# A change to a kernel

A Trainium2 kernel in raw Bass. Each change is traced through the code before it is run; then its result is given, and at the end why.

## The inputs

From the reference program:

~~~python
D_MODEL = 1024
BATCH = 1
SEQ = 256
DEPTH = 2
DEC_BATCH = 8
DEC_SEQ = 8
PAST_LEN = 2048
PAGE_SIZE = 128
N_A_LAYERS = DEPTH // 2
N_B_LAYERS = DEPTH - N_A_LAYERS
FFN_DIM = 2816
GDN_HEADS = 8
GDN_DK = 128
GDN_DV = 128
GDN_QK_DIM = GDN_HEADS * GDN_DK
GDN_V_DIM = GDN_HEADS * GDN_DV
GDN_CONV_DIM = 2 * GDN_QK_DIM + GDN_V_DIM
GDN_IN_DIM = GDN_CONV_DIM + GDN_V_DIM + 2 * GDN_HEADS
CONV_W = 4
GDN_CHUNK = 64
MLA_HEADS = 8
Q_LORA = 512
KV_LORA = 256
NOPE_DIM = 128
ROPE_DIM = 64
V_HEAD_DIM = 128
QK_HEAD_DIM = NOPE_DIM + ROPE_DIM
ROPE_THETA = 10000.0
Q_BLOCK = 128
EPS = 1e-6
kernel_name = "yoco_gdn_mla_macaron_decode_step"
~~~

The reference program's inputs, by name, type and shape:

~~~text
x_prompt: float32 [1, 256, 1024]
x_sample: float32 [8, 8, 1024]
state_gdn: float32 [1, 8, 8, 128, 128]
state_conv: float32 [1, 8, 3, 3072]
cache_ckv: float32 [160, 128, 256]
cache_kpe: float32 [160, 128, 64]
page_table: int32 [8, 16]
norm_pre: float32 [2, 3, 1024]
norm_post: float32 [2, 3, 1024]
ffn_in: float32 [2, 2, 1024, 5632]
ffn_out: float32 [2, 2, 2816, 1024]
gdn_w_in: float32 [1, 1024, 4112]
gdn_conv_w: float32 [1, 4, 3072]
gdn_dt_bias: float32 [1, 8]
gdn_a_log: float32 [1, 8]
gdn_norm: float32 [1, 128]
gdn_w_out: float32 [1, 1024, 1024]
mla_kvin_norm: float32 [1024]
mla_w_dkv: float32 [1024, 320]
mla_kv_norm: float32 [256]
mla_w_uk: float32 [256, 1024]
mla_w_uv: float32 [256, 1024]
mla_w_dq: float32 [1, 1024, 512]
mla_q_norm: float32 [1, 512]
mla_w_uq: float32 [1, 512, 1536]
mla_w_o: float32 [1, 1024, 1024]
~~~

## The kernel

This version passes the check below. Parts that the changes do not touch are left out, as marked.

~~~python
from contextlib import ExitStack
import numpy as np
import concourse.bass as bass
from concourse import mybir
from concourse.alu_op_type import AluOpType as ALU
ACT = mybir.ActivationFunctionType
AX = mybir.AxisListType
F32 = mybir.dt.float32
F32R = mybir.dt.float32r
I32 = mybir.dt.int32
P = 128
D_MODEL, SEQ, DEC_B, DEC_S = 1024, 256, 8, 8
FFN_DIM, HEADS, CONV_W = 2816, 8, 4
PAST, PAGE, KV_LORA, ROPE, NOPE, Q_LORA = 2048, 128, 256, 64, 128, 512
NSMP = DEC_B * DEC_S
TOK = SEQ + NSMP
KT = D_MODEL // P
HT = FFN_DIM // P
CHUNK = 16 * P
EPS = 1e-6
SCALE = (NOPE + ROPE) ** -0.5
NPAGES = DEC_B * (PAST // PAGE)
SEQ_PAGES = PAST // PAGE
# ... lines 24 to 30 left out
BASE, NCHUNK = {}, 0
for _name, _n in PARTS:
    BASE[_name] = NCHUNK
# ... lines 34 to 84 left out
def build(nc, io):
    ctx = ExitStack()
    with ctx:
        def sb(name, shape, dt=F32, where=ctx):
            return where.enter_context(nc.sbuf_tensor(name, shape, dt))
        def sem(name):
            return ctx.enter_context(nc.semaphore(name))
        raw = [sb(f"raw{i}", [P, CHUNK]) for i in range(2)]
# ... lines 93 to 112 left out
        ctok = sb("ctok", [P, 3, KV_LORA])
# ... lines 114 to 140 left out
        ctx.enter_context(nc.sbuf_tensor("arena_end", [P, AW], F32))
        psum = ctx.enter_context(nc.psum_tensor("psum", [P, 8, 512], F32))
        bank = [psum[:, i, :] for i in range(8)]
# ... lines 144 to 148 left out
        hi_ready, lo_ready, chunk_done = sem("hi_ready"), sem("lo_ready"), sem("chunk_done")
# ... lines 150 to 160 left out
        def load_chunk(sp, c0, pair=0):
            c = c0 + 2 * pair
            if c0 >= 2:
                sp.wait_ge(lo_ready, c - 1)
            sp.dma_start(raw[c0 % 2][:, :], io["wts"][bass.ds(c, 1), :, :].rearrange("a p n -> p (a n)")) \
              .then_inc(raw_landed[c0 % 2], 16)
        def split_hi(act, c0, pair=0):
            if isinstance(pair, int) and c0 + 2 * pair >= NCHUNK:
                return
            act.wait_ge(raw_landed[c0 % 2], 16 * (c0 // 2 + 1) + 16 * pair)
            if c0 >= 2:
                act.wait_ge(chunk_done, c0 + 2 * pair - 1)
            act.activation(w_hi[c0 % 2][:, :], raw[c0 % 2][:, :], ACT.Copy).then_inc(hi_ready, 1)
        def split_lo(eng, c0, pair=0):
            if isinstance(pair, int) and c0 + 2 * pair >= NCHUNK:
                return
            eng.wait_ge(hi_ready, c0 + 2 * pair + 1)
            eng.wait_ge(lo_ready, c0 + 2 * pair)
            eng.tensor_tensor(w_lo[c0 % 2][:, :], raw[c0 % 2][:, :], w_hi[c0 % 2][:, :].bitcast(F32),
                              ALU.subtract).then_inc(lo_ready, 1)
# ... lines 181 to 193 left out
        def dense_pair(pe, c0, outs0, outs1, first, stat_q):
            pe.wait_ge(hi_ready, c0 + 1)
            pe.wait_ge(lo_ready, c0 + 1)
            def low(k):
                pe.wait_ge(h_lo_ready, first + k + 1)
                for n, o in enumerate(outs0):
                    last = pe.matmul(o, wtile(w_hi, c0, n * KT + k), h_lo[:, k, :], start=False, stop=(k == KT - 1))
                if k == KT - 1:
                    last.then_inc(chunk_done, 1)
                for n, o in enumerate(outs1):
                    pe.matmul(o, wtile(w_hi, c0 + 1, n * KT + k), h_lo[:, k, :], start=False, stop=False)
# ... lines 205 to 278 left out
        def residual_dve(dve, s, pre=None, q=0, c1=None):
            def scale(m):
# ... lines 281 to 284 left out
            def low(m):
                if pre is not None:
                    low_dve(dve, pre[0], m, pre[1])
# ... lines 288 to 341 left out
        def keep_busy(pe, n, b, width=512):
            src = con[:, COFF["level"]:COFF["level"] + width] if width > P else ones[:, 0:width]
            for _ in range(n):
                pe.matmul(bank[b][:, 0:width], ones[:, :], src, start=True, stop=True)
# ... lines 346 to 611 left out
        def gdn_in_dve(dve):
# ... lines 613 to 647 left out
            def front(i, t, c0, pair=0):
                dve.wait_ge(chunk_done, c0 + 2 * pair + 1)
                for n in range(2):
                    b = bank[2 * (c0 % 2) + n]
                    one = pre[:, bass.ds(t + n, 1), :].rearrange("p a n -> p (a n)")
                    dve.tensor_tensor(one[:, 3:3 + SEQ], b[:, 0:SEQ], r_pre[:, 0:SEQ], ALU.mult).then_inc(pre_ready, 1)
# ... lines 654 to 667 left out
            def silu(i, t):
                for n in range(2):
# ... lines 670 to 672 left out
                    dve.tensor_tensor(one[:, 0:SEQ], arena[:, c:c + SEQ], arena[:, e:e + SEQ], ALU.mult).then_inc(qkv_ready, 1)
# ... lines 674 to 691 left out
            for z in range(5):
                if z < 4:
                    dve.wait_ge(chunk_done, BASE["z"] + z + 1)
# ... lines 695 to 703 left out
        def gdn_in_pool(pool):
# ... lines 705 to 710 left out
            pool.tensor_copy(pack[:, :, 0, :], pre[:, :, SEQ:SEQ + 3]).then_inc(packed, 1)
# ... lines 712 to 716 left out
            pool.dma_start(at(A_PRE, G * DEC_B * P), io["s0"][0]).then_inc(s0_landed, 16)
# ... lines 718 to 740 left out
        def qk_act(act, z):
            if z == 1:
                act.wait_ge(stat_done, STATS["qk"])
                act.activation(q_row, bank[4][0:NQK, 0:TOK], ACT.Ln, bias=epsc[0:NQK, :]).then_inc(ln_done, 1)
                act.wait_ge(ln_done, STATS["qk"])
                act.activation(q_row, q_row, ACT.Exp, scale=-0.5).then_inc(qk_r, 1)
        def qk_dve(dve, z):
# ... lines 748 to 754 left out
            else:
                for t in range(8 * (z - 2), 8 * (z - 2) + 8):
                    dve.wait_ge(factor_wide, t + 1)
                    scale = P ** -0.5 if t < HEADS else 1.0
# ... lines 759 to 761 left out
        def core_pe(pe, g):
# ... lines 763 to 860 left out
            for i in range(G):
# ... lines 862 to 865 left out
                last = pe.matmul(so[:, i, 0, :], VB[2][0:NSMP, i, :], U(QM, i, 2), start=False, stop=False,
                                 skip_group_check=True)
# ... lines 868 to 910 left out
        def core_act(act, g):
            for i in range(G):
                act.wait_ge(gr_done, G * g + i + 1)
                act.activation(EG[:, i, :], bank[i][:, 0:TOK], ACT.Exp).then_inc(eg_ready, 1)
            act.wait_ge(dt_diff, 3 * G * (g + 1))
            act.activation(DT[:, :, 0:SEQ], DT[:, :, 0:SEQ], ACT.Exp).then_inc(dt_exp, 1)
            act.activation(DT[0:NSMP, :, SEQ:TOK], DT[0:NSMP, :, SEQ:TOK], ACT.Exp).then_inc(dt_exp, 1)
# ... lines 918 to 934 left out
            act.activation(NW1, e(0, P), ACT.Copy).then_inc(e_act, 1)
            act.wait_ge(e_pe, NE_PE * g + 3)
            act.activation(NQ(g)[:, :, 0, :], e(2, NSMP), ACT.Copy).then_inc(e_act, 1)
            act.wait_ge(e_pe, NE_PE * g + 4)
            act.activation(S1, e(3, P), ACT.Copy).then_inc(e_act, 1)
# ... lines 940 to 943 left out
            act.activation(o_row, bank[7][0:G, 0:TOK], ACT.Ln, scale=1 / P, bias=epsc[0:G, :]).then_inc(ln_done, 1)
            act.wait_ge(ln_done, STATS[f"o{g}"])
            act.activation(o_row, o_row, ACT.Exp, scale=-0.5).then_inc(o_r, 1)
        def core_dve(dve, g):
# ... lines 948 to 979 left out
            dve.tensor_copy(EGL[:, g, :, :], EG[:, :, SEQ - 1:TOK:DEC_S]).then_inc(pad_ready, 1)
        def core_dve2(dve, g):
# ... lines 982 to 1009 left out
            dve.tensor_copy(y[:, hs, P:SEQ], e(1, P)).then_inc(e_dve, 1)
# ... lines 1011 to 1054 left out
        def core_dve_qg(dve, g):
            dve.wait_ge(eg_ready, G * (g + 1))
            dve.wait_ge(tk_done, 3 * (g + 1))
            for i in range(G):
                dve.tensor_tensor(QG1(g)[:, i, :], qkvz[:, G * g + i, P:SEQ], EG[:, i, P:SEQ], ALU.mult).then_inc(qg_ready, 1)
                dve.tensor_tensor(NQ(g)[:, i, 1, :], qkvz[:, G * g + i, SEQ:TOK], EG[:, i, SEQ:TOK], ALU.mult) \
                   .then_inc(qg_ready, 1)
        def core_pool(pool, g):
# ... lines 1063 to 1079 left out
            for i in range(G):
                pool.tensor_tensor(S0[:, i, :, :], S0[:, i, :, :],
                                   EGL[:, g, i, 1:9].unsqueeze(2).to_broadcast([P, DEC_B, P]), ALU.mult).then_inc(s0_decayed, 1)
# ... lines 1083 to 1085 left out
            pool.dma_start(io["sgs"][g], at(A_PRE, G * DEC_B * P)).then_inc(ss_out, 16)
            if g + 1 < NG:
                pool.wait_ge(ss_out, 16 * (g + 1))
                pool.dma_start(at(A_PRE, G * DEC_B * P), io["s0"][g + 1]).then_inc(s0_landed, 16)
# ... lines 1090 to 1092 left out
        def gout_act(act):
# ... lines 1094 to 1096 left out
            for h in range(HEADS):
                act.activation(h_hi[:, h, :], y[:, h, :], ACT.Copy).then_inc(oh_ready, 1)
# ... lines 1099 to 1123 left out
        def next_high(act, m):
            act.activation(h2_hi[:, m, :], x[:, m, :], ACT.Identity, scale=gpre(3)(m)).then_inc(h_hi_ready, 1)
# ... lines 1126 to 1137 left out
        def kv_dve(dve):
# ... lines 1139 to 1143 left out
            dve.wait_ge(chunk_done, c + 1)
            for ct in range(2):
                dve.tensor_tensor(ckvT[:, ct, :], bank[5 + ct][:, 0:TOK], r_pre[:, :], ALU.mult).then_inc(kv_taken, 1)
            dve.wait_ge(chunk_done, c + 2)
            dve.tensor_tensor(kp_raw, bank[7][0:ROPE, 0:TOK], r_pre[0:ROPE, :], ALU.mult).then_inc(kv_taken, 1)
# ... lines 1149 to 1151 left out
            dve.tensor_tensor(kp_c, kp_raw, cc("cos", TOK, ROPE), ALU.mult).then_inc(kv_step, 1)
# ... lines 1153 to 1158 left out
            dve.tensor_tensor(kp_s, bank[5][0:ROPE, 0:TOK], cc("sin", TOK, ROPE), ALU.mult).then_inc(kv_step, 1)
# ... lines 1160 to 1165 left out
        NP = DEC_B // 2
        QP = 4
        NQT = SEQ_PAGES // QP
        NUN = NP * NQT
        HP = PAGE // 2
        PGW = 2 * P + HP
        UW = QP * 2 * PGW
        CW_ = QP * 2 * 2 * P
        NTS = 3
        qlat = marena[:, 0:16 * TOK].rearrange("p (c h t) -> p c h t", c=2, h=HEADS)
        o_ = 16 * TOK
        uoff = [h_plain[:, 0:UW], h_plain[:, UW:2 * UW], marena[:, o_:o_ + UW]]
        slot = [u.rearrange("p (g s n) -> p g s n", g=QP, s=2) for u in uoff]
        qd = marena[:, o_:o_ + 4 * TOK].rearrange("p (t n) -> p t n", t=4)
        o_ += UW
        plain = marena[:, o_:o_ + CW_].rearrange("p (g s c) -> p g s c", g=QP, s=2)
        o_ += CW_
# ... lines 1183 to 1192 stand in the diff
        pst = ssx
        sn = r_post[:, 0:NP * NSMP]
        oacc = [sqx[p][:, 0:KV_LORA] for p in range(NP)]
        ust = lambda i, j: lnv[:, 8 * i + j:8 * i + j + 1]
        nst = lambda j, p=0, n=1: lnv[:, 128 + 4 * j + p:128 + 4 * j + p + n]
        aland = [sem(f"aland{i}") for i in range(NTS)]
        bland = [sem(f"bland{i}") for i in range(NTS)]
        (dq_taken, dq_sq, dq_sum, dq_n, qn_hi, qn_lo, qp_taken, qp_rot, qp_step, qpe_ready, qnh, qnl, uk_done,
         qlat_ready, ctok_t, ctok_ready) = (sem(n) for n in (
             "dq_taken", "dq_sq", "dq_sum", "dq_n", "qn_hi", "qn_lo", "qp_taken", "qp_rot", "qp_step",
             "qpe_ready", "qnope_hi", "qnope_lo", "uk_done", "qlat_ready", "ctok_t", "ctok_ready"))
        (ps_done, ps_masked, ps_max, ps_exp, ps_norm, pt_done, pt_taken, po_done, po_hi, po_lo) = (sem(n) for n in (
            "ps_done", "ps_masked", "ps_max", "ps_exp", "ps_norm", "pt_done", "pt_taken", "po_done", "po_hi", "po_lo"))
        (q_packed, n_scores, n_stat, n_exp, n_tr, n_trt, n_pv, n_acc) = (sem(n) for n in (
            "q_packed", "new_scores", "new_stat", "new_exp", "new_transposed", "new_t_taken", "new_values",
            "new_acc"))
        (s_done, s_mx, s_exp, s_alpha, s_tr, s_trt, c_tr, c_dve, c_act, pv_page, s_l, s_o, s_nrm, s_ot, s_hi, s_lo) = (
            sem(n) for n in ("scores_done", "unit_max", "numerators", "unit_alpha", "num_transposed", "num_t_taken",
                             "page_transposed", "plain_dve", "plain_act", "values_page", "denominator", "values_merged",
                             "out_normed", "out_transposed", "out_hi", "out_lo"))
        qlat0_ready = sem("qlat0_ready")
        uv_done = sem("uv_done")
        PU = [(h, qt) for h in range(HEADS) for qt in range(2)]
        def mla_q_pe(pe):
# ... lines 1217 to 1233 left out
            dense_in(pe, c, 0, 4, 4, [bank[n][:, 0:TOK] for n in range(4)], q_hi, q_lo).then_inc(chunk_done, 1)
            pe.wait_ge(ctok_ready, 3)
            dense_in(pe, c + 1, 0, 4, 4, [bank[4 + n][:, 0:TOK] for n in range(4)], q_hi, q_lo).then_inc(chunk_done, 1)
            pe.wait_ge(qnl, 4)
            dense_in(pe, c + 2, 0, 4, 4, [bank[n][:, 0:TOK] for n in range(4)], q_hi, q_lo).then_inc(chunk_done, 1)
            c = BASE["uk"]
            pe.wait_ge(hi_ready, c + 1)
            pe.wait_ge(lo_ready, c + 1)
            pe.wait_ge(qnl, 8)
            for h in range(HEADS):
# ... lines 1244 to 1247 left out
                for ct in range(2):
                    b = (2 * h + ct + 4) % 8
                    if h >= 4:
                        pe.wait_ge(qlat_ready, 2 * (h - 4) + 2)
# ... lines 1252 to 1260 left out
            last.then_inc(chunk_done, 1)
        def mla_q_act(act):
            c = BASE["dq"]
            for j in range(2):
                split_hi(act, c + 2 + j)
# ... lines 1266 to 1272 left out
            for t in range(4):
                act.wait_ge(dq_n, t + 1)
                act.activation(ol_hi[:, 8 + t, :], qd[:, t, :], ACT.Copy).then_inc(qn_hi, 1)
            c = BASE["uq"]
            for half_ in range(2):
                act.wait_ge(chunk_done, c + 1 + half_)
                for n in range(4):
                    act.activation(ol_hi[:, 4 * half_ + n, :], bank[4 * half_ + n][:, 0:TOK], ACT.Copy).then_inc(qnh, 1)
                split_hi(act, c + 2 + half_)
            act.wait_ge(chunk_done, c + 3)
            for n in range(4):
                act.activation(y[:, n, :], bank[n][:, 0:TOK], ACT.Copy).then_inc(qp_taken, 1)
            split_hi(act, c + 4)
# ... lines 1286 to 1292 stand in the diff
            for j in range(2):
                dve.wait_ge(chunk_done, c + j + 1)
                for n in range(2):
                    dve.tensor_tensor(qd[:, 2 * j + n, :], bank[2 * j + n][:, 0:TOK], r_pre[:, :], ALU.mult) \
                       .then_inc(dq_taken, 1)
                split_lo(dve, c + 2 + j)
                if j == 0:
                    dve.wait_ge(dq_sq, 2)
# ... lines 1301 to 1306 left out
            dve.tensor_copy(ctok[:, 0:2, :], bank[6][:, :].rearrange("p (u c) -> p u c", u=2)).then_inc(ctok_ready, 2)
            dve.tensor_copy(ctok[0:NSMP, 2, :], bank[7][0:NSMP, 0:KV_LORA]).then_inc(ctok_ready, 1)
# ... lines 1309 to 1317 left out
            for half_ in range(2):
                for n in range(4):
                    h = 4 * half_ + n
                    dve.wait_ge(qnh, h + 1)
                    dve.tensor_tensor(ol_lo[:, h, :], bank[h][:, 0:TOK], ol_hi[:, h, :].bitcast(F32), ALU.subtract) \
                       .then_inc(qnl, 1)
                split_lo(dve, c + 2 + half_)
            for n in range(4):
                dve.wait_ge(qp_taken, n + 1)
                dve.tensor_tensor(y[:, 4 + n, :], y[:, n, :], cc("cos", TOK), ALU.mult).then_inc(qp_step, 1)
            for n in range(4):
# ... lines 1329 to 1335 stand in the diff
                else:
                    dve.wait_ge(chunk_done, BASE["uk"] + 1)
                dve.wait_ge(qlat0_ready, h + 1)
                dve.tensor_copy(qlat[:, 1, h, :], bank[(2 * h + 5) % 8][:, 0:TOK]).then_inc(qlat_ready, 2)
                n, q = h // 2, h % 2
# ... lines 1341 to 1348 stand in the diff
            nk, qs = (qt + 1) * P, slice(qt * P, (qt + 1) * P)
            if n >= 1:
                pe.wait_ge(ps_masked, n + n // 2)
            o = bank[PS_BANK][:, 0:nk]
            pe.matmul(o, qlat[:, 0, h, qs], ckvT[:, 0, 0:nk], start=True, stop=False)
            pe.matmul(o, qlat[:, 1, h, qs], ckvT[:, 1, 0:nk], start=False, stop=False)
            pe.matmul(o, qpe[:, h, qs], kpeT[:, 0:nk], start=False, stop=True).then_inc(ps_done, 1)
        def p_numerators_pe(pe, m):
# ... lines 1357 to 1372 stand in the diff
                    last = pe.matmul(bank[PO_BANK][:, ct * P:(ct + 1) * P], ctok[:, kt, ct * P:(ct + 1) * P],
                                     pt_[m % 2][:, kt, :], start=(kt == 0), stop=(kt == qt))
            last.then_inc(po_done, 1)
        def p_exp_act(act, n):
            nk = (PU[n][1] + 1) * P
            act.wait_ge(ps_max, 2 * n + 2)
            act.activation(ps_[n % 4][:, 0:nk], ps_[n % 4][:, 0:nk], ACT.Exp, scale=SCALE,
                           bias=pst[:, 4 * n + 1:4 * n + 2], accum_out=pst[:, 4 * n + 2:4 * n + 3]).then_inc(ps_exp, 1)
        def p_transposed_act(act, m):
            qt = PU[m][1]
            act.wait_ge(pt_done, m + 1)
            if m >= 2:
                act.wait_ge(po_done, m - 1)
            act.activation(pt_[m % 2][:, 0:qt + 1, :],
                           bank[PP_BANK][:, 0:(qt + 1) * P].rearrange("p (k q) -> p k q", k=qt + 1), ACT.Copy) \
               .then_inc(pt_taken, 1)
        def p_high_act(act, m):
            h, qt = PU[m]
            act.wait_ge(po_done, m + 1)
            act.activation(ol_hi[:, 2 * h:2 * h + 2, qt * P:(qt + 1) * P],
                           bank[PO_BANK][:, 0:2 * P].rearrange("p (c q) -> p c q", c=2), ACT.Copy).then_inc(po_hi, 1)
        def p_mask_dve(dve, n):
            h, qt = PU[n]
            nk = (qt + 1) * P
            dve.wait_ge(ps_done, n + 1)
            if n >= 4:
                dve.wait_ge(pt_done, n - 3)
            dst, src = ps_[n % 4], bank[PS_BANK]
            if qt:
                dve.tensor_copy(dst[:, 0:P], src[:, 0:P]).then_inc(ps_masked, 1)
            dve.tensor_tensor(dst[:, nk - P:nk], src[:, nk - P:nk], cc("causal", P), ALU.add).then_inc(ps_masked, 1)
            dve.wait_ge(ps_masked, n + 1 + (n + 1) // 2)
            dve.tensor_reduce(pst[:, 4 * n:4 * n + 1], dst[:, 0:nk], AX.X, ALU.max).then_inc(ps_max, 1)
            dve.wait_ge(ps_max, 2 * n + 1)
            dve.tensor_scalar(pst[:, 4 * n + 1:4 * n + 2], pst[:, 4 * n:4 * n + 1], -SCALE, None, ALU.mult) \
               .then_inc(ps_max, 1)
        def p_norm_dve(dve, m):
            nk = (PU[m][1] + 1) * P
            dve.wait_ge(ps_exp, m + 1)
            dve.reciprocal(pst[:, 4 * m + 3:4 * m + 4], pst[:, 4 * m + 2:4 * m + 3]).then_inc(ps_norm, 1)
            dve.wait_ge(ps_norm, 2 * m + 1)
            dve.tensor_scalar(ps_[m % 4][:, 0:nk], ps_[m % 4][:, 0:nk], pst[:, 4 * m + 3:4 * m + 4], None, ALU.mult) \
               .then_inc(ps_norm, 1)
        def p_low_dve(dve, m):
            h, qt = PU[m]
            dve.wait_ge(po_hi, m + 1)
            dve.tensor_tensor(ol_lo[:, 2 * h:2 * h + 2, qt * P:(qt + 1) * P],
                              bank[PO_BANK][:, 0:2 * P].rearrange("p (c q) -> p c q", c=2),
                              ol_hi[:, 2 * h:2 * h + 2, qt * P:(qt + 1) * P].bitcast(F32), ALU.subtract).then_inc(po_lo, 1)
        def new_scores_pe(pe):
            pe.wait_ge(q_packed, 4)
            ks = slice(SEQ, TOK)
            for p in range(NP):
                o = bank[V_BANK][:, p * NSMP:(p + 1) * NSMP]
                pe.matmul(o, qpk[:, 0, p, :], ckvT[:, 0, ks], start=True, stop=False)
# ... lines 1428 to 1443 stand in the diff
            act.wait_ge(n_stat, 3)
            for p in range(NP):
                act.activation(sn[:, p * NSMP:(p + 1) * NSMP], sn[:, p * NSMP:(p + 1) * NSMP], ACT.Exp, scale=SCALE,
# ... lines 1447 to 1453 stand in the diff
            dve.wait_ge(n_scores, 1)
            dve.tensor_tensor(sn, bank[V_BANK][:, 0:NP * NSMP], cc("smask", NP * NSMP), ALU.add).then_inc(n_stat, 1)
            dve.wait_ge(n_stat, 1)
            dve.tensor_reduce(nst(0, 0, NP), sn.rearrange("p (b k) -> p b k", b=NP), AX.X, ALU.max).then_inc(n_stat, 1)
            dve.wait_ge(n_stat, 2)
# ... lines 1459 to 1467 stand in the diff
            pe.wait_ge(aland[i % NTS], 16 * QP * (i // NTS + 1))
# ... lines 1469 to 1487 stand in the diff
            for g in range(QP):
                last = pe.transpose(bank[T_BANK][:, g * P:(g + 1) * P], pbuf[i % 2][:, g * P:(g + 1) * P], ident)
            last.then_inc(s_tr, 1)
        def page_plain_pe(pe, i, g):
            if g == 0:
                pe.wait_ge(c_dve, 2 * i) if i else None
                if i and i % NQT == 1 and i > NQT:
                    pe.wait_ge(s_lo, 2 * (i // NQT))
            elif g == 1:
                pe.wait_ge(c_act, 2 * i) if i else None
            elif g == 2:
                pe.wait_ge(c_dve, 2 * i + 1)
            else:
                pe.wait_ge(c_act, 2 * i + 1)
            for s in range(2):
                for w in range(2):
                    o = (2 * s + w) * P
                    last = pe.transpose(bank[C_BANK[g % 2]][:, o:o + P], slot[i % NTS][:, g, s, w * P:(w + 1) * P], ident)
            last.then_inc(c_tr, 1)
        def values_pe(pe, i):
            pe.wait_ge(s_trt, i + 1)
            pe.wait_ge(c_dve, 2 * (i + 1))
            pe.wait_ge(c_act, 2 * (i + 1))
            pe.wait_ge(s_o, i) if i else pe.wait_ge(n_acc, NP)
            for g in range(QP):
                for s in range(2):
                    rows = slice(s * NSMP, (s + 1) * NSMP)
                    last = pe.matmul(bank[V_BANK][rows, 0:KV_LORA], pts[:, g, rows], plain[:, g, s, :],
                                     start=(g == 0), stop=(g == QP - 1))
                last.then_inc(pv_page, 1)
        def outputs_pe(pe, p):
            pe.wait_ge(s_nrm, 2 * (p + 1))
            pe.wait_ge(c_dve, min(2 * NUN, 2 * (NQT * (p + 1) + 1)))
            for ct in range(2):
# ... lines 1522 to 1567 stand in the diff
                if i:
                    act.wait_ge(pv_page, QP * (i - 1) + g + 1)
                act.activation(plain[:, g, :, :], bank[C_BANK[g % 2]][:, :].rearrange("p (s c) -> p s c", s=2), ACT.Copy) \
                   .then_inc(c_act, 1)
            def high(p):
                act.wait_ge(s_ot, p + 1)
# ... lines 1574 to 1599 stand in the diff
        def obank(c):
# ... lines 1601 to 1608 stand in the diff
                dve.wait_ge(s_mx, 3 * i + 2)
                dve.tensor_scalar(ust(i, 2), ust(i, 1), -SCALE, None, ALU.mult).then_inc(s_mx, 1)
            def copy_plain(i, g):
                dve.wait_ge(c_tr, QP * i + g + 1)
                if i:
                    dve.wait_ge(pv_page, QP * (i - 1) + g + 1)
                dve.tensor_copy(plain[:, g, :, :], bank[C_BANK[g % 2]][:, :].rearrange("p (s c) -> p s c", s=2)) \
                   .then_inc(c_dve, 1)
            def merge(i):
                p = i // NQT
                dve.wait_ge(s_alpha, i + 1)
                if i % NQT:
                    dve.wait_ge(s_l, i)
                old = ust(i - 1, 5) if i % NQT else nst(2, p)
                dve.scalar_tensor_tensor(out=ust(i, 5), in0=old, scalar=ust(i, 4), in1=ust(i, 3), op0=ALU.mult, op1=ALU.add) \
                   .then_inc(s_l, 1)
                dve.wait_ge(pv_page, QP * (i + 1))
                dve.wait_ge(s_o, i) if i % NQT else dve.wait_ge(n_acc, NP)
                dve.scalar_tensor_tensor(out=oacc[p], in0=oacc[p], scalar=ust(i, 4), in1=bank[V_BANK][:, 0:KV_LORA],
                                         op0=ALU.mult, op1=ALU.add).then_inc(s_o, 1)
            def norm(p):
                i = NQT * p + NQT - 1
                dve.wait_ge(s_l, i + 1)
                dve.reciprocal(ust(i, 6), ust(i, 5)).then_inc(s_nrm, 1)
                dve.wait_ge(s_nrm, 2 * p + 1)
                dve.wait_ge(s_o, i + 1)
                if p:
                    dve.wait_ge(s_ot, p)
                dve.tensor_scalar(osb, oacc[p], ust(i, 6), None, ALU.mult).then_inc(s_nrm, 1)
            def low(p):
                for c in range(2):
# ... lines 1640 to 1690 stand in the diff
            p, q = i // NQT, i % NQT
            if i >= NTS:
                eng.wait_ge(c_tr, QP * (i - NTS + 1))
            for g in range(QP):
                n = page_of(eng, 2 * p + s, QP * q + g)
                eng.dma_start(slot[i % NTS][:, g, s, :], io["cache_t"][bass.ds(n, 1), :, :].rearrange("a p n -> p (a n)")) \
                   .then_inc(land[i % NTS], 16)
        def uv_pe(pe):
            c = BASE["uv"]
            pe.wait_ge(hi_ready, c + 1)
            pe.wait_ge(lo_ready, c + 1)
            pe.wait_ge(s_lo, 2 * NP)
            pe.wait_ge(po_lo, NU)
            for h in range(HEADS):
# ... lines 1705 to 1710 left out
                last.then_inc(uv_done if h < HEADS - 1 else chunk_done, 1)
        def uv_act(act):
            for h in range(HEADS):
                if h < HEADS - 1:
                    act.wait_ge(uv_done, h + 1)
                else:
                    act.wait_ge(chunk_done, BASE["uv"] + 1)
                act.activation(h_hi[:, h, :], bank[h][:, 0:TOK], ACT.Copy).then_inc(oh_ready, 1)
# ... lines 1719 to 1731 left out
        def out_dve_splits(dve, name):
            for j in range(3):
                split_lo(dve, BASE[name] + 2 + j)
# ... lines 1735 to 1742 left out
        def _(sp):
            sp.dma_start(x[:, :, :], io["x_t"]).then_inc(x_landed, 16)
            sp.dma_start(par[:, :], io["params"]).then_inc(x_landed, 16)
            load_chunk(sp, 0)
            load_chunk(sp, 1)
            sp.dma_start(con[:, :], io["consts"]).then_inc(con_landed, 16)
            sp.dma_start(pages[:, :], io["page_table"]).then_inc(con_landed, 16)
            with sp.Fori(0, (BASE["uk"] - 1) // 2) as j:
                for i in range(2):
                    load_chunk(sp, 2 + i, j)
            sp.wait_ge(con_landed, 32)
            sp.wait_ge(chunk_done, BASE["dq"] + 2)
            load_pages(sp, 0, aland, 0)
            load_pages(sp, 0, aland, 1)
# ... lines 1757 to 1771 stand in the diff
                for i in range(2):
                    load_chunk(sp, c + i, j)
            for m in range(0, KT, 2):
                sp.wait_ge(x_ready, 5 * KT + m + 2)
                sp.dma_start(io["y_t"][:, m:m + 2, :], x[:, m:m + 2, :]).then_inc(out_done, 16)
            sp.wait_ge(out_done, 16 * (KT // 2))
        @block.gpsimd
        def _(pool):
# ... lines 1780 to 1783 left out
            pool.wait_ge(chunk_done, BASE["gates"])
            pool.dma_start(arena[:, A_HIST:A_HIST + 24 * DEC_B * 3], io["hist"]).then_inc(s0_landed, 16)
# ... lines 1786 to 1792 left out
            pool.wait_ge(chunk_done, BASE["dq"] + 2)
# ... lines 1794 to 1919 left out
def pack_weights(i):
# ... lines 1921 to 1940 left out
    uk = i["mla_w_uk"].reshape(2, P, HEADS, NOPE)
# ... lines 1942 to 2001 left out
~~~

## The check

Each version is built for the chip and then run in the instruction-level simulator with its race detector on. The run must end, and the outputs must be finite and agree with the reference within bounds. A version can fail by a data race, a semaphore race, a deadlock, NaN or inf, wrong values, a read of memory that it has not written, or a refusal by the build. The simulator fills memory that was never written with NaN and refuses most reads of bytes that still belong to an earlier tile. The race detector takes semaphore waits and drains, with what follows from them, as order. Queue order serves between TensorE's matmuls and transposes, except in the row-tile case below; on another engine it does not order a compute instruction's write after an earlier compute instruction's read, whatever the distance. It also counts as data races, when nothing orders them, two engines on one PSUM bank and 32-partition quadrant, reads included; two matmuls from different row tiles of one tiling mode into one bank and quadrant; and two Pool instructions in which different Q7 cores both read or both write the same 16 partitions, the cores being counted from each operand's start partition. A wait on an engine's compute instruction covers its earlier compute instructions. Most reads of SBUF or PSUM bytes last written under another tensor's name are refused, padding included.

## Change 1, to the kernel above

~~~diff
--- before.py
+++ after.py
@@ -1183,10 +1183,10 @@
         qpe = marena[0:ROPE, o_:o_ + HEADS * TOK].rearrange("p (h t) -> p h t", h=HEADS)
         assert 2 * UW <= H2 and o_ + HEADS * TOK <= AW - H2 - 2 * 2 * HEADS * TOK
         RQ, RT = (BASE["uk"] + 1) % 2, BASE["uk"] % 2
-        qpk = raw[RQ][:, 0:3 * NP * P].rearrange("p (c b q) -> p c b q", c=3, b=NP)
-        pts = raw[RT][:, 0:QP * P].rearrange("p (g q) -> p g q", g=QP)
-        ptn = raw[RT][0:NSMP, 512:512 + NP * P].rearrange("p (b q) -> p b q", b=NP)
-        osb = raw[RT][:, 1024:1024 + KV_LORA]
+        qpk = raw[RT][:, 0:3 * NP * P].rearrange("p (c b q) -> p c b q", c=3, b=NP)
+        pts = raw[RQ][:, 0:QP * P].rearrange("p (g q) -> p g q", g=QP)
+        ptn = raw[RQ][0:NSMP, 512:512 + NP * P].rearrange("p (b q) -> p b q", b=NP)
+        osb = raw[RQ][:, 1024:1024 + KV_LORA]
         ps_ = [yflat[:, i * 256:(i + 1) * 256] for i in range(4)]
         pt_ = [yflat[:, 1024 + i * 256:1024 + (i + 1) * 256].rearrange("p (k q) -> p k q", k=2) for i in range(2)]
         pbuf = [yflat[:, 1536 + i * 512:1536 + (i + 1) * 512] for i in range(2)]
@@ -1286,7 +1286,6 @@
             for h in range(HEADS):
                 act.wait_ge(uk_done, 2 * h + 1)
                 act.activation(qlat[:, 0, h, :], bank[(2 * h + 4) % 8][:, 0:TOK], ACT.Copy).then_inc(qlat0_ready, 1)
-            split_hi(act, BASE["uk"] + 2)
         def mla_q_dve(dve):
             c = BASE["dq"]
             dve.wait_ge(rpre_ready, 5)
@@ -1329,7 +1328,6 @@
                 dve.wait_ge(qp_rot, n + 1)
                 dve.wait_ge(qp_step, n + 1)
                 dve.tensor_tensor(y[:, n, :], bank[n][:, 0:TOK], cc("sin", TOK), ALU.mult).then_inc(qp_step, 1)
-            split_lo(dve, c + 4)
             for h in range(HEADS):
                 if h < HEADS - 1:
                     dve.wait_ge(uk_done, 2 * h + 2)
@@ -1341,8 +1339,7 @@
                 rows = slice(ROPE * q, ROPE * q + ROPE)
                 dve.wait_ge(qp_step, 4 + n + 1)
                 dve.tensor_tensor(qpe[:, h, :], y[rows, 4 + n, :], y[rows, n, :], ALU.add).then_inc(qpe_ready, 1)
-            split_lo(dve, BASE["uk"] + 2)
-        S_BANK, PS_BANK, PP_BANK, PO_BANK, T_BANK, V_BANK, C_BANK = 0, 1, 2, 3, 4, 5, (6, 7)
+        S_BANK, PS_BANK, PP_BANK, PO_BANK, T_BANK, V_BANK, C_BANK = 0, 2, 3, 3, 4, 5, (6, 7)
         NU = len(PU)
         def p_scores_pe(pe, n):
             h, qt = PU[n]
@@ -1357,16 +1354,14 @@
             h, qt = PU[m]
             pe.wait_ge(ps_norm, 2 * m + 2)
             if m >= 1:
-                pe.wait_ge(pt_taken, m)
+                pe.wait_ge(po_lo, m)
             for kt in range(qt + 1):
                 last = pe.transpose(bank[PP_BANK][:, kt * P:(kt + 1) * P], ps_[m % 4][:, kt * P:(kt + 1) * P], ident)
             last.then_inc(pt_done, 1)
         def p_values_pe(pe, m):
             h, qt = PU[m]
             pe.wait_ge(pt_taken, m + 1)
-            if m >= 1:
-                pe.wait_ge(po_lo, m)
-            else:
+            if m == 0:
                 pe.wait_ge(n_acc, 2)
             for ct in range(2):
                 for kt in range(qt + 1):
@@ -1428,16 +1423,17 @@
                 pe.matmul(o, qpk[:, 1, p, :], ckvT[:, 1, ks], start=False, stop=False)
                 last = pe.matmul(o, qpk[0:ROPE, 2, p, :], kpeT[:, ks], start=False, stop=True)
             last.then_inc(n_scores, 1)
+        def new_bank(p):
+            return bank[PO_BANK if p < 2 else V_BANK][:, (p % 2) * KV_LORA:(p % 2 + 1) * KV_LORA]
         def new_values_pe(pe):
             pe.wait_ge(n_exp, NP)
             for p in range(NP):
                 last = pe.transpose(bank[T_BANK][0:NSMP, p * P:(p + 1) * P], sn[:, p * NSMP:(p + 1) * NSMP], ident)
             last.then_inc(n_tr, 1)
             pe.wait_ge(n_trt, 1)
+            pe.wait_ge(pt_taken, 1)
             for p in range(NP):
-                b = PO_BANK if p < 2 else V_BANK
-                last = pe.matmul(bank[b][:, (p % 2) * KV_LORA:(p % 2 + 1) * KV_LORA], ptn[:, p, :], ctok[0:NSMP, 2, :],
-                                 start=True, stop=True)
+                last = pe.matmul(new_bank(p), ptn[:, p, :], ctok[0:NSMP, 2, :], start=True, stop=True)
                 if p % 2:
                     last.then_inc(n_pv, 1)
         def new_exp_act(act):
@@ -1447,7 +1443,7 @@
                                bias=nst(1, p), accum_out=nst(2, p)).then_inc(n_exp, 1)
         def new_transposed_act(act):
             act.wait_ge(n_tr, 1)
-            act.wait_ge(lo_ready, BASE["uk"] + 3)
+            act.wait_ge(lo_ready, BASE["uk"] + 2)
             act.activation(ptn, bank[T_BANK][0:NSMP, 0:NP * P].rearrange("p (b q) -> p b q", b=NP), ACT.Copy) \
                .then_inc(n_trt, 1)
         def new_mask_dve(dve):
@@ -1459,9 +1455,8 @@
             dve.tensor_scalar(nst(1, 0, NP), nst(0, 0, NP), -SCALE, None, ALU.mult).then_inc(n_stat, 1)
         def new_acc_dve(dve):
             for p in range(NP):
-                b = PO_BANK if p < 2 else V_BANK
                 dve.wait_ge(n_pv, p // 2 + 1)
-                dve.tensor_copy(oacc[p], bank[b][:, (p % 2) * KV_LORA:(p % 2 + 1) * KV_LORA]).then_inc(n_acc, 1)
+                dve.tensor_copy(oacc[p], new_bank(p)).then_inc(n_acc, 1)
         def scores_pe(pe, i):
             p = i // NQT
             t = slot[i % NTS]
@@ -1469,19 +1464,20 @@
             pe.wait_ge(bland[i % NTS], 16 * QP * (i // NTS + 1))
             if i >= 1:
                 pe.wait_ge(s_exp, i)
-            o = [bank[S_BANK][s * NSMP:(s + 1) * NSMP, :].rearrange("p (g n) -> p g n", g=QP) for s in range(2)]
+            o = [[bank[S_BANK + f][s * NSMP:(s + 1) * NSMP, 0:QP * HP].rearrange("p (g n) -> p g n", g=QP) for f in range(2)]
+                 for s in range(2)]
             for w in range(2):
-                for s in range(2):
-                    pe.matmul(o[s], qpk[:, w, p, s * NSMP:(s + 1) * NSMP], t[:, :, s, w * P:(w + 1) * P],
-                              start=(w == 0), stop=False, skip_group_check=True)
-                if w == 1:
-                    pe.wait_ge(s_done, 2 * i + 1)
-                for s in range(2):
-                    f = (s + w) % 2
-                    rows = slice(f * ROPE, (f + 1) * ROPE)
-                    last = pe.matmul(o[s][:, :, f * HP:(f + 1) * HP], qpk[rows, 2, p, s * NSMP:(s + 1) * NSMP],
-                                     t[rows, :, s, 2 * P:PGW], start=False, stop=(w == 1), skip_group_check=True)
-                last.then_inc(s_done, 1)
+                for f in range(2):
+                    for s in range(2):
+                        pe.matmul(o[s][f], qpk[:, w, p, s * NSMP:(s + 1) * NSMP],
+                                  t[:, :, s, w * P + f * HP:w * P + (f + 1) * HP], start=(w == 0), stop=False)
+            for s, f in ((0, 0), (1, 1), (0, 1), (1, 0)):
+                rows = slice(f * ROPE, (f + 1) * ROPE)
+                last = pe.matmul(o[s][f], qpk[rows, 2, p, s * NSMP:(s + 1) * NSMP], t[rows, :, s, 2 * P:PGW],
+                                 start=False, stop=True)
+            last.then_inc(s_done, 1)
+        def s_banks():
+            return psum[:, S_BANK:S_BANK + 2, 0:QP * HP].rearrange("p f (g n) -> p f g n", g=QP)
         def numerators_pe(pe, i):
             pe.wait_ge(s_exp, i + 1)
             pe.wait_ge(s_trt, i) if i else pe.wait_ge(n_trt, 1)
@@ -1522,46 +1518,50 @@
                 last = pe.transpose(bank[C_BANK[0]][:, ct * P:(ct + 1) * P], osb[:, ct * P:(ct + 1) * P], ident)
             last.then_inc(s_ot, 1)
         def attention_pe(pe):
+            pe.wait_ge(qlat_ready, 2 * 5)
+            keep_busy(pe, 2, 4)
             pe.wait_ge(qlat_ready, 2 * HEADS)
             pe.wait_ge(qpe_ready, HEADS)
-            for n in range(NUN + 2):
+            p_scores_pe(pe, 0)
+            for n in range(NUN):
+                scores_pe(pe, n)
                 if n == 0:
-                    p_scores_pe(pe, 0)
                     new_scores_pe(pe)
-                if n < NUN:
-                    scores_pe(pe, n)
-                if 1 <= n <= NUN:
+                else:
                     numerators_pe(pe, n - 1)
-                if n < NUN:
-                    page_plain_pe(pe, n, 0)
-                    page_plain_pe(pe, n, 1)
-                if 1 <= n <= NUN:
+                page_plain_pe(pe, n, 0)
+                page_plain_pe(pe, n, 1)
+                if n < NU - 1:
+                    p_numerators_pe(pe, n)
+                if n > 0:
                     values_pe(pe, n - 1)
-                if 1 <= n < NU:
-                    p_scores_pe(pe, n)
-                if n < NUN:
-                    page_plain_pe(pe, n, 2)
-                    page_plain_pe(pe, n, 3)
-                if 1 <= n <= NU:
-                    p_numerators_pe(pe, n - 1)
-                if n >= 2:
-                    p_values_pe(pe, n - 2)
+                page_plain_pe(pe, n, 2)
+                page_plain_pe(pe, n, 3)
                 if n == 0:
                     new_values_pe(pe)
-                if n and n % NQT == 0 and n <= NUN:
+                if n < NU - 1:
+                    p_values_pe(pe, n)
+                    p_scores_pe(pe, n + 1)
+                if n > 0 and n % NQT == 0:
                     outputs_pe(pe, n // NQT - 1)
+            numerators_pe(pe, NUN - 1)
+            p_numerators_pe(pe, NU - 1)
+            values_pe(pe, NUN - 1)
+            p_values_pe(pe, NU - 1)
+            outputs_pe(pe, NP - 1)
         def attention_act(act):
             def numerators(i):
                 act.wait_ge(s_mx, 3 * (i + 1))
                 if i >= 2:
                     act.wait_ge(s_tr, i - 1)
-                act.activation(pbuf[i % 2], bank[S_BANK][:, :], ACT.Exp, scale=SCALE, bias=ust(i, 2), accum_out=ust(i, 3)) \
+                act.activation(pbuf[i % 2].rearrange("p (g f n) -> p f g n", g=QP, f=2), s_banks(), ACT.Exp, scale=SCALE,
+                               bias=ust(i, 2), accum_out=ust(i, 3)) \
                    .then_inc(s_exp, 1)
                 old = ust(i - 1, 1) if i % NQT else nst(0, i // NQT)
                 act.activation(ust(i, 4), old, ACT.Exp, scale=SCALE, bias=ust(i, 2)).then_inc(s_alpha, 1)
             def transposed(i):
                 act.wait_ge(s_tr, i + 1)
-                act.wait_ge(pv_page, QP * i) if i else act.wait_ge(lo_ready, BASE["uk"] + 3)
+                act.wait_ge(pv_page, QP * i) if i else act.wait_ge(lo_ready, BASE["uk"] + 2)
                 act.activation(pts, bank[T_BANK][:, :].rearrange("p (g q) -> p g q", g=QP), ACT.Copy).then_inc(s_trt, 1)
             def copy_plain(i, g):
                 act.wait_ge(c_tr, QP * i + g + 1)
@@ -1574,26 +1574,31 @@
                 for c in range(2):
                     act.activation(olv(ol_hi, p, c), obank(c), ACT.Copy).then_inc(s_hi, 1)
             pack_act(act)
-            for n in range(NUN + 2):
+            for n in range(NUN):
+                if n < NU - 1:
+                    p_exp_act(act, n)
                 if n == 0:
                     new_exp_act(act)
-                if 1 <= n <= NUN:
+                else:
                     transposed(n - 1)
-                if n < NUN:
-                    numerators(n)
-                    copy_plain(n, 1)
-                if n < NU:
-                    p_exp_act(act, n)
-                if n < NUN:
-                    copy_plain(n, 3)
-                if 1 <= n <= NU:
-                    p_transposed_act(act, n - 1)
-                if n >= 2:
-                    p_high_act(act, n - 2)
+                numerators(n)
+                if n < NU - 1:
+                    p_transposed_act(act, n)
+                copy_plain(n, 1)
+                copy_plain(n, 3)
                 if n == 0:
                     new_transposed_act(act)
-                if n and n % NQT == 0 and n <= NUN:
+                if n < NU - 1:
+                    p_high_act(act, n)
+                else:
+                    p_exp_act(act, n)
+                if n > 0 and n % NQT == 0:
                     high(n // NQT - 1)
+            transposed(NUN - 1)
+            p_transposed_act(act, NU - 1)
+            p_high_act(act, NU - 1)
+            high(NP - 1)
+            split_hi(act, BASE["uk"] + 2)
         def olv(a, p, c):
             t0 = SEQ + 2 * DEC_S * p
             return a[:, c:2 * HEADS:2, t0:t0 + 2 * DEC_S].rearrange("p h (s t) -> p s h t", s=2)
@@ -1601,8 +1606,8 @@
             return bank[C_BANK[0]][:, c * P:(c + 1) * P].rearrange("p (s h t) -> p s h t", s=2, h=HEADS)
         def attention_dve(dve):
             def row_max(i):
-                dve.wait_ge(s_done, 2 * (i + 1))
-                dve.tensor_reduce(ust(i, 0), bank[S_BANK][:, :], AX.X, ALU.max).then_inc(s_mx, 1)
+                dve.wait_ge(s_done, i + 1)
+                dve.tensor_reduce(ust(i, 0), psum[:, S_BANK:S_BANK + 2, 0:QP * HP], AX.XY, ALU.max).then_inc(s_mx, 1)
                 dve.wait_ge(s_mx, 3 * i + 1)
                 old = ust(i - 1, 1) if i % NQT else nst(0, i // NQT)
                 dve.tensor_tensor(ust(i, 1), ust(i, 0), old, ALU.max).then_inc(s_mx, 1)
@@ -1640,51 +1645,53 @@
                     dve.wait_ge(s_hi, 2 * p + 2)
                     dve.tensor_tensor(olv(ol_lo, p, c), obank(c), olv(ol_hi, p, c).bitcast(F32), ALU.subtract).then_inc(s_lo, 1)
             pack_dve(dve)
-            dve.wait_ge(qpe_ready, HEADS)
-            for n in range(NUN + 3):
+            split_lo(dve, BASE["uk"] + 1)
+            for n in range(NUN):
+                p_mask_dve(dve, n)
+                if n < NU - 1:
+                    p_norm_dve(dve, n)
                 if n == 0:
-                    p_mask_dve(dve, 0)
                     new_mask_dve(dve)
-                if n < NUN:
-                    row_max(n)
-                if n == 0:
-                    p_norm_dve(dve, 0)
-                if n >= 3:
-                    p_low_dve(dve, n - 3)
-                if n < NUN:
-                    copy_plain(n, 0)
-                if 1 <= n <= NUN:
+                row_max(n)
+                copy_plain(n, 0)
+                if n > 0:
                     merge(n - 1)
                     if n % NQT == 0:
                         norm(n // NQT - 1)
-                if 1 <= n < NU:
-                    p_mask_dve(dve, n)
-                if n < NUN:
-                    copy_plain(n, 2)
-                if 1 <= n < NU:
-                    p_norm_dve(dve, n)
+                copy_plain(n, 2)
                 if n == 0:
                     new_acc_dve(dve)
-                if n and n % NQT == 0 and n <= NUN:
+                if n < NU - 1:
+                    p_low_dve(dve, n)
+                else:
+                    p_norm_dve(dve, n)
+                if n > 0 and n % NQT == 0:
                     low(n // NQT - 1)
+            merge(NUN - 1)
+            norm(NP - 1)
+            p_low_dve(dve, NU - 1)
+            low(NP - 1)
+            split_lo(dve, BASE["uk"] + 2)
         def qpk_dst(c):
             return qpk[:, c, :, :].rearrange("p b (s h t) -> p (b s) h t", s=2, h=HEADS)
         def qlat_smp(c):
             return qlat[:, c, :, SEQ:TOK].rearrange("p h (b t) -> p b h t", b=DEC_B)
+        def qpe_smp():
+            return qpe[:, :, SEQ:TOK].rearrange("p h (b t) -> p b h t", b=DEC_B)
         def pack_pool(pool):
-            pool.wait_ge(lo_ready, BASE["uk"] + 2)
-            pool.wait_ge(qlat_ready, 2 * HEADS)
+            pool.wait_ge(lo_ready, BASE["uk"] + 1)
+            pool.wait_ge(chunk_done, BASE["uk"] + 1)
+            pool.wait_ge(qlat0_ready, HEADS)
             pool.tensor_copy(qpk_dst(0), qlat_smp(0)).then_inc(q_packed, 1)
         def pack_dve(dve):
-            dve.wait_ge(lo_ready, BASE["uk"] + 2)
             dve.wait_ge(qlat_ready, 2 * HEADS)
             dve.tensor_copy(qpk_dst(1), qlat_smp(1)).then_inc(q_packed, 1)
+            dve.wait_ge(qpe_ready, HEADS)
+            dve.tensor_copy(qpk_dst(2)[0:ROPE], qpe_smp()).then_inc(q_packed, 1)
         def pack_act(act):
-            act.wait_ge(lo_ready, BASE["uk"] + 2)
+            act.wait_ge(lo_ready, BASE["uk"] + 1)
             act.wait_ge(qpe_ready, HEADS)
-            act.activation(qpk_dst(2)[0:ROPE], qpe[:, :, SEQ:TOK].rearrange("p h (b t) -> p b h t", b=DEC_B), ACT.Copy)                .then_inc(q_packed, 1)
-            act.activation(qpk_dst(2)[ROPE:P], qpe[:, :, SEQ:TOK].rearrange("p h (b t) -> p b h t", b=DEC_B), ACT.Copy) \
-               .then_inc(q_packed, 1)
+            act.activation(qpk_dst(2)[ROPE:P], qpe_smp(), ACT.Copy).then_inc(q_packed, 1)
         def page_of(eng, b, n):
             return eng.value_load(pages[0:1, SEQ_PAGES * b + n:SEQ_PAGES * b + n + 1], min_val=0, max_val=io["n_phys"] - 1)
         def load_pages(eng, s, land, i):
@@ -1757,15 +1764,14 @@
             load_chunk(sp, BASE["uk"] + 1)
             sp.wait_ge(qn_hi, 4)
             sp.wait_ge(qn_lo, 4)
-            load_pages(sp, 0, aland, 2)
-            load_chunk(sp, BASE["uk"] + 2)
-            for i in range(NTS, NUN):
+            for i in range(2, NUN):
                 load_pages(sp, 0, aland, i)
             sp.wait_ge(n_scores, 1)
-            sp.wait_ge(s_done, 2 * NUN)
-            load_chunk(sp, BASE["uk"] + 3)
+            sp.wait_ge(s_done, NUN)
+            load_chunk(sp, BASE["uk"] + 2)
             sp.wait_ge(pv_page, QP * NUN)
             sp.wait_ge(s_ot, NP)
+            load_chunk(sp, BASE["uk"] + 3)
             load_chunk(sp, BASE["uk"] + 4)
             c = BASE["uk"] + 5
             with sp.Fori(0, (NCHUNK - c) // 2) as j:
~~~

### Trace

1. The diff, hunk by hunk.
   - Buffers: `qpk` moves to `raw[RT]`; `pts`, `ptn` and `osb` move to `raw[RQ]`.
   - `mla_q_act` loses `split_hi(uk+2)`; `mla_q_dve` loses `split_lo(c + 4)` and `split_lo(uk+2)`.
   - Banks: S=0 (with 1), PS=2, PP=PO=3.
   - `p_numerators_pe` now waits `po_lo`, and `p_values_pe` loses its `po_lo` wait and keeps `n_acc`.
   - `new_bank` is added, `new_values_pe` gains `pt_taken >= 1`, and `new_transposed_act` waits `lo_ready >= uk+2`.
   - `scores_pe` uses two banks and one `s_done` increment; `s_banks` is new.
   - The PE, ACT and DVE attention loops are reordered, and `keep_busy` on bank 4 is added.
   - `row_max` uses `AX.XY`.
   - The pack functions change waits and engines.
   - The sync queue loads chunk uk+2 after the scores and uk+3 after the values.

2. Raw slots. Chunk uk lies in `raw[uk % 2]`, which is RT; uk+1 lies in RQ. Do the packs overwrite chunk uk too early? Pool and ACT wait `lo_ready >= uk+1`, which is `split_lo(uk)`, itself behind `hi_ready`. DVE waits `qlat_ready >= 16`, set by its own later copies, and that wait covers its earlier `split_lo`. Chunk uk+2 is loaded into RT only after `n_scores >= 1` and `s_done >= NUN`. Chunk uk+3 enters RQ after `pv_page >= 64` and `s_ot >= 4`. The slots are safe against the chunk traffic.

3. Moved splits. With three uq chunks, `c + 4` is uk+1; its `split_lo` now follows `pack_dve`. It waits `hi_ready >= uk+2`, whose `split_hi(act, c + 4)` remains. Writers of `ptn` and of `pts` at i=0 wait `lo_ready >= uk+2`; `osb` follows through `s_o`, `pv_page` and `s_trt`. `split_hi(uk+2)` now ends the ACT loop, after its load can be issued. This closes.

4. Bank 3, shared by PP and PO. Unit m: the transposes wait `po_lo >= m`, ACT reads and raises `pt_taken` to m+1, `p_values_pe` waits `pt_taken >= m+1`, then ACT and DVE read. For the new tokens, `new_values_pe` waits `pt_taken >= 1` before writing bank 3, and `p_values_pe(0)` waits `n_acc >= 2`. No overlap is left there.

5. Score banks. `o[s][f]` is bank f, partitions 64s to 64s+63, columns 0 to 255. Each of the four outputs gets start at w=0, w=1, then one rope matmul. Rope row tile is 64f, so bank 0 takes row tile 0 and bank 1 takes row tile 64 only; two row tiles of the 64-row mode never meet in one bank and quadrant. `row_max` waits `s_done >= i+1`, raised by the last matmul. The next scores wait `s_exp >= i`, which follows `s_mx`. All 256 columns on 128 partitions of both banks are written. ACT reads p f g n and writes `pbuf` at g*128 + f*64 + n, matching the transposes. The Trainium skill states that trn2 lets one instruction read several PSUM banks.

6. `keep_busy(pe, 2, 4)` waits `qlat_ready >= 10`. Bank 4 served heads 0 and 4 with ct=0; the DVE copy of head 4 waited `qlat0_ready >= 5`, so ACT has read it. This closes.

7. Packs. `q_packed` receives 1 from Pool, 2 from DVE and 1 from ACT, total 4. Pool reads `qlat[:, 0]` behind `qlat0_ready >= 8`. DVE reads qpe behind `qpe_ready >= 8`. Partition ranges are legal. Who then waits `q_packed`? Among printed lines only `new_scores_pe`: `pe.wait_ge(q_packed, 4)`.

8. Reader order on the PE, trip 0. Before: `p_scores_pe(pe, 0)`, `new_scores_pe(pe)`, then `scores_pe(pe, n)`. After: `p_scores_pe(pe, 0)`, then `scores_pe(pe, n)`, then under `if n == 0:` `new_scores_pe(pe)`. So `scores_pe(0)` runs ahead of the `q_packed` wait. Does it carry its own? Its body is fully printed: waits on `aland[0] >= 64` and `bland[0] >= 64`, and `s_exp` only for `i >= 1`. Its first matmul reads `qpk[:, 0, 0, 0:64]`, written by Pool; w=1 reads the plane DVE writes; the rope matmuls read halves written by DVE and ACT.

9. Could an earlier wait imply the packs? `attention_pe` waits `qlat_ready >= 16` and `qpe_ready >= 8`. Both are raised in `mla_q_dve`, before `pack_dve`, and they are what the packs themselves wait for. `p_scores_pe(0)` has no wait at n=0. `aland[0]` comes from the sync queue, whose loads for i=0 stand after `chunk_done >= dq+2`, long before packing. The Pool lines issuing `bland` are left out; even if they followed `pack_pool`, Pool's `pack_pool` has no wait for the DVE or ACT packs. Per the Trainium skill, engines run in parallel and only semaphores join them. The matmuls of `scores_pe(0)` can read `raw[RT]` while DVE and ACT still write it. The bytes were written earlier under the same tensor name by the chunk uk load, so no unwritten-memory refusal comes first.

10. Remaining loop order. Trip 0: PE `p_numerators_pe(0)` needs `ps_norm >= 2`; DVE gives it after `p_exp_act(0)`, before anything blocked on PE later than `scores_pe(0)` and `new_scores_pe`. Page copies alternate with `c_dve`, `c_act`. A middle trip, n=4: `outputs_pe(0)` waits `c_dve >= 10`, reached by `copy_plain(4, 2)` in the same trip, ahead of `low(0)`. In the last trip, n=15, `p_exp_act(15)` precedes `p_norm_dve(15)`, and the epilogue supplies the rest. No cycle shows.

11. Weighing: banks, slots and counts close. The read of `qpk` in `scores_pe(0)` ahead of `q_packed >= 4` stays open on every schedule, since no semaphore links the DVE and ACT packs to it. Possible wrong values would come from the same access, but the unordered write and read are met first. The forecast is a data race on `raw[RT]`.

Verdict before the run: it fails with a data race (chance of passing: 4 in 100).

### Result

The version failed with a data race.

~~~text
RaceCondition: Single-core race (core 0)
READ(raw1) without proper synchronization with prior op WRITE(raw1) which is Pool instruction #173, but this READ is only synchronized with Pool instructions through #160.
Prior Instruction I-1428 :  PL TensorCopy wait:S[qlat0_ready]>=8 out=[dt.float32@raw1_set:[[2048, 128], [1, 512]]] in=[dt.float32@marena_set+256:[[12312, 128], [8, 8], [320, 8], [1, 8]]]  update:S[q_packed]++1
Current Instruction I-10037 :  PE Matmult wait:S[bland0]>=64 out=[dt.float32@psum_set:[[4096, 64], [1, 256]]] in=[dt.float32@h_plain_set:[[5120, 128], [640, 4], [1, 64]], dt.float32@raw1_set:[[2048, 128], [1, 64]]] start_tensor_calc=True stop_tensor_calc=False tile_size=(128, 64) tile_position=(0, 0) 
~~~

## Trying a fix

Steps 8 and 9 found it. I-10037 is the first matmul of `scores_pe(0)`, reading `raw1`. I-1428 is the plane 0 copy in `pack_pool`, Pool #173, while `bland0` covers only #160. The repair needs `q_packed >= 4` ahead of `scores_pe(0)`, which orders all four packs.

~~~diff
--- before.py
+++ after.py
@@ -1524,4 +1524,5 @@
             pe.wait_ge(qpe_ready, HEADS)
             p_scores_pe(pe, 0)
+            pe.wait_ge(q_packed, 4)
             for n in range(NUN):
                 scores_pe(pe, n)
~~~

The wait covers the Pool pack, both DVE packs and the ACT pack, so every plane of `qpk` is ordered before `scores_pe(0)`, and later trips inherit it. The packs need only `lo_ready`, `chunk_done`, `qlat0_ready`, `qlat_ready` and `qpe_ready`, all raised before this point, so no cycle is expected. The wait inside `new_scores_pe` stays and is already met. The remaining risk is a second fault in the reordered loops or the shared banks that this race hid. Chance of passing: 86 in 100.

The patched version passed the check.

The run confirms that the added wait removes the race and that no second fault was hidden behind it; the patched version was not run on a chip. The patch cures the fault and keeps the new loop order, with `p_scores_pe(pe, 0)` still ahead of the wait. Calling `new_scores_pe(pe)` before the loop should also order the packs, at the price of part of the reordering; that was not run. "`bland0` covers only #160" is a guess: the message names no semaphore for #160, and the Pool loads are left out.

## Why change 1 failed

The deciding rule, that engines run in parallel and are joined only by semaphores, is in the Trainium skill's architecture page. Before the change `new_scores_pe(pe)` stood ahead of `scores_pe(pe, n)` in trip 0, so its wait protected both readers of `qpk`.

A chip has the same unordered read. Whether stale chunk data would actually be read there is not run.

The trace in hindsight. One clause of step 9 is false for Pool: `qlat_ready` and `qpe_ready` are not what its pack waits for, since `pack_pool` waits `lo_ready`, `chunk_done` and `qlat0_ready`. The conclusion does not rest on that clause. Step 8 decided it, and step 9 closed the escape through `qlat_ready`, `qpe_ready` and `aland`. Step 9 left the Pool lines that feed `bland` open, because they are left out, and argued only that the DVE and ACT packs stay unordered whatever those lines say. The message settles that doubt: Pool's plane races too, and it is the pair reported. The patched version differs by one wait, so on the simulator the banks, raw slots and loop order closed in steps 2 to 7 and 10 hold.

To carry over. When a reordered loop moves one reader of a packed buffer ahead of another, check which reader carried the wait on the packing semaphore. That wait, or another that follows from all the packs, must stand on the queue ahead of the first reader; waits on the packs' own inputs do not stand in for it.
